# A change to a kernel

A Trainium2 kernel in Tile for eight cores. Each change is traced through the code before it is run; then its result is given, and at the end why.

## The inputs

From the reference program:

~~~python
D_MODEL = 1024
BATCH = 1
SEQ = 1024
DEPTH = 2
N_POOL_LAYERS = DEPTH // 2
N_ATTN_LAYERS = DEPTH - N_POOL_LAYERS
POOL_WINDOWS = (2, 4, 8, 16)
N_POOL_GROUPS = len(POOL_WINDOWS)
POOL_GROUP_DIM = D_MODEL // N_POOL_GROUPS
BRANCHES = ((128, 1), (512, 4), (2048, 16))
N_BRANCHES = len(BRANCHES)
HEAD_DIM = 64
N_HEADS = D_MODEL // HEAD_DIM
D_ATTN = N_HEADS * HEAD_DIM
ATTN_BLOCK = 128
D_FF = 2816
CONV_WIDTH = 3
EPS = 1e-6
ADA_SCALE = 0.5
kernel_name = "yoco_pool_dilated_alibi_hybrid"
_drawn_inputs = setup_float32
def setup_float32(seed: int = 0) -> dict:
    key = jax.random.key(0)
    ks = jax.random.split(key, 24)
    def nrm(k, shape, scale):
        return jax.random.normal(k, shape, jnp.float32) * scale
    D, F, G = D_MODEL, D_FF, N_BRANCHES
    return {
        "x": nrm(ks[0], (BATCH, SEQ, D), 1.0),
        "c": nrm(ks[1], (BATCH, D), 1.0),
        "ada_w": nrm(ks[2], (DEPTH, D, 6 * D), ADA_SCALE * D ** -0.5),
        "ada_b": nrm(ks[3], (DEPTH, 6 * D), 0.02),
        "norm1_g": 1.0 + nrm(ks[4], (DEPTH, D), 0.05),
        "norm2_g": 1.0 + nrm(ks[5], (DEPTH, D), 0.05),
        "pool_w_in": nrm(ks[6], (N_POOL_LAYERS, D, D), D ** -0.5),
        "pool_w_grp": nrm(ks[7], (N_POOL_LAYERS, N_POOL_GROUPS, POOL_GROUP_DIM, POOL_GROUP_DIM), POOL_GROUP_DIM ** -0.5),
        "pool_scale": 1.0 + nrm(ks[8], (N_POOL_LAYERS, D), 0.1),
        "pool_w_out": nrm(ks[9], (N_POOL_LAYERS, D, D), D ** -0.5),
        "kv_norm_g": 1.0 + nrm(ks[10], (D,), 0.05),
        "kv_ada_w": nrm(ks[11], (D, 2 * D), ADA_SCALE * D ** -0.5),
        "kv_ada_b": nrm(ks[12], (2 * D,), 0.02),
        "w_kv": nrm(ks[13], (D, 2 * G * D_ATTN), D ** -0.5),
        "attn_w_q": nrm(ks[14], (N_ATTN_LAYERS, D, G * D_ATTN), D ** -0.5),
        "attn_w_o": nrm(ks[15], (N_ATTN_LAYERS, D_ATTN, D), D_ATTN ** -0.5),
        "ffn_w_up": nrm(ks[16], (DEPTH, D, 2 * F), D ** -0.5),
        "ffn_conv_w": nrm(ks[17], (DEPTH, CONV_WIDTH, F), CONV_WIDTH ** -0.5),
        "ffn_conv_b": nrm(ks[18], (DEPTH, F), 0.02),
        "ffn_w_down": nrm(ks[19], (DEPTH, F, D), F ** -0.5),
        "final_g": 1.0 + nrm(ks[20], (D,), 0.05),
    }
def setup_float32(seed=0):
    import zlib
    import numpy as np
    out = dict(_drawn_inputs(seed))
    spreads = {}
    factors = {'norm1_g': 3.693, 'norm2_g': 2.726, 'kv_norm_g': 6.883, 'kv_ada_b': 8.0, 'ffn_conv_b': 8.0}
    for name, (base, spread) in spreads.items():
        noise = np.random.default_rng([zlib.crc32(name.encode()), seed]).standard_normal(out[name].shape)
        drawn = base * np.exp(spread * noise) if base else spread * noise
        out[name] = __import__('jax').numpy.asarray(drawn.astype(out[name].dtype))
    for name, factor in factors.items():
        out[name] = (out[name] * factor).astype(out[name].dtype)
    return out
def setup_inputs():
    return {k: jnp.asarray(v).astype(jnp.bfloat16) for k, v in setup_float32(0).items()}
~~~

## The kernel

This version passes the check below. Parts that the changes do not touch are left out, as marked.

~~~python
import math
import ml_dtypes
import numpy as np
import concourse.bass as bass
from concourse import mybir
BF = mybir.dt.bfloat16
FP = mybir.dt.float16
F32 = mybir.dt.float32
I32 = mybir.dt.int32
A = mybir.AluOpType
AF = mybir.ActivationFunctionType
AX = mybir.AxisListType
NCORE = 8
C = 8
FS = 352
FCH = (128, 128, 96)
DIL = (1, 4, 16)
WIN = (2, 4, 8, 16)
NEG = -1e30
HS = 64.0
def input_shard_spec():
    return {}
def _slopes():
    def pow2(m):
        start = 2.0 ** (-(2.0 ** -(math.log2(m) - 3)))
        return [start ** (i + 1) for i in range(m)]
    n = 48
    c = 2 ** math.floor(math.log2(n))
    s = np.asarray(pow2(c) + pow2(2 * c)[0::2][: n - c], dtype=np.float32)
    return (-np.sort(-s)).reshape(3, 16)
def _bias_table():
    sl = _slopes()
    out = np.full((NCORE, 128, 2, 3, 256), NEG, np.float32)
    q = np.arange(128)[:, None]
    k = np.arange(256)[None, :]
    d01 = q + 128 - k
    ok01 = (d01 >= 0) & (d01 <= 128)
# ... lines 38 to 41 left out
    for r in range(NCORE):
        for e in range(2):
            for b in range(3):
                d, ok = (d2, ok2) if b == 2 else (d01, ok01)
                bias = -sl[b, 2 * r + e] * (d * DIL[b]).astype(np.float32)
                out[r, :, e, b, :] = np.where(ok, bias, np.float32(NEG))
    return out.reshape(NCORE * 128, 2 * 3 * 256)
def _band_table():
    out = np.zeros((NCORE, 80, 2, 4, 64), np.float32)
    for r in range(NCORE):
        for h in range(2):
            t0 = 512 * h + 64 * r
            row_t = np.arange(t0 - 16, t0 + 64)
            for g, w in enumerate(WIN):
                for j in range(64):
                    t = t0 + j
                    cnt = min(t + 1, w)
                    m = (row_t >= 0) & (row_t <= t) & (row_t > t - w)
                    out[r, :, h, g, j] = m / cnt - (row_t == t)
    return out.reshape(NCORE * 80, 512).astype(np.float16)
def _unit_table():
    ident = np.eye(128, dtype=np.float32)
    ones = np.full((128, 128), 1.0 / 1024.0, np.float32)
    return np.concatenate([ident, ones], 1).astype(ml_dtypes.bfloat16)
def _sel_table():
    f = np.zeros((128, 4, 128), np.float32)
    ft = np.zeros((128, 4, 128), np.float32)
    for r in range(4):
        for i in range(128):
            p1 = 4 * (i % 32) + r
            f[i, r, p1] = 1.0
            ft[p1, r, i] = 1.0
    return np.concatenate([f.reshape(128, 512), ft.reshape(128, 512)], 1).astype(ml_dtypes.bfloat16)
def _mask_table():
    m = np.zeros((128, 2, 4), np.float32)
    for i in range(128):
        m[i, 0, i // 32] = 1.0
    m[:, 1] = -m[:, 0]
    return m.reshape(128, 8)
def kernel(tc, ins, outs):
    nc = tc.nc
    pid = nc.sync.partition_id()
    pidg = nc.gpsimd.partition_id()
    T_unit = nc.inline_tensor(_unit_table(), name="t_unit")
    T_sel = nc.inline_tensor(_sel_table(), name="t_sel")
    T_mask = nc.inline_tensor(_mask_table(), name="t_mask")
    T_band = nc.inline_tensor(_band_table(), name="t_band")
    T_bias = nc.inline_tensor(_bias_table(), name="t_bias")
    from contextlib import ExitStack
    with ExitStack() as st:
        P0 = st.enter_context(tc.sbuf_pool(name="p0", bufs=1))
        TM = st.enter_context(tc.sbuf_pool(name="tm", bufs=2))
        PS = st.enter_context(tc.psum_pool(name="ps", bufs=1))
        def T(shape, dt, name, pool=P0, **kw):
            kw.setdefault("tag", name)
            return pool.tile(shape, dt, name=name, **kw)
        def ps_mm(dt=F32, w=512):
            return PS.tile([128, w], dt, name="mm", tag="mm", bufs=4)
        def ps_tp(dt=BF):
            return PS.tile([128, 1024], dt, name="tp", tag="tp", bufs=2)
        def ps_s():
            return PS.tile([128, 512], F32, name="tp", tag="tp", bufs=2)
        def ps_o():
            return PS.tile([128, 512], F32, name="po", tag="po", bufs=2)
        E = mybir.EngineType
        V, S, PE, G = nc.vector, nc.scalar, nc.tensor, nc.gpsimd
        dma, dma2, dma3 = nc.sync.dma_start, nc.scalar.dma_start, nc.gpsimd.dma_start
        def behind(inst, *earlier):
            for e in earlier:
                tc.add_manual_dep(
                    inst.ins,
                    e.ins.name,
                    mybir.DependencyInfo(mybir.DependencyClass.Sync, mybir.DependencyReason.DATA),
                    reason="pace",
                )
            return inst
        gA = T([128, 8, 2], F32, "gA")
        gB = T([128, 8, 2], F32, "gB")
        gG = T([128, 8, 1], F32, "gG")
        gC = T([128, 8, 8], F32, "gC")
        ag = [T([128, 8, 512], FP, f"ag{h}") for h in range(2)]
        rs = [T([128, 8, 512], FP, f"rs{h}") for h in range(2)]
        fo = [t[:].bitcast(BF) for t in ag]
        ao = [T([128, 8, 64], FP, f"ao{h}") for h in range(2)]
        shared = [gA, gB, gG, gC, *ag, *rs, *ao]
        cc = st.enter_context(
            tc.collective(replica_groups=[list(range(8))], shared_outs=[t[:] for t in shared], sems=24)
        )
        sems = list(cc.sems)
        def xchg(dst, src, **pat):
            s = sems.pop()
            inc = cc.remote_dma_broadcast_einops(dst[:], src[:], remote_sem=s, **pat)
            cc.wait_inc(s, inc, acquire=[dst[:]])
        E1 = st.enter_context(ExitStack())
        EP = E1.enter_context(tc.sbuf_pool(name="ep", bufs=1))
        win = T([128, 8, 1024], BF, "win", EP)
        wa = T([128, 8, 256], BF, "wa", EP)
        xt = [T([80, 1024], BF, f"xt{h}", EP) for h in range(2)]
        crow = T([128, 8], BF, "crow", EP)
        brow = T([1, 1664], BF, "brow", EP)
        unit = T([128, 256], BF, "unit")
        ident, onesd = unit[:, 0:128], unit[:, 128:256]
        vrow = T([56, 128], BF, "vrow", EP)
        band = T([80, 2, 4, 64], FP, "band", EP)
        sel = T([128, 1024], BF, "sel")
        selF = sel[:, 0:512].rearrange("p (r i) -> p r i", r=4)
        selT = sel[:, 512:1024].rearrange("p (r i) -> p r i", r=4)
        ada = ins["ada_w"]
        ada0 = ada[0].rearrange("(p k) c -> p k c", p=128)
        ada1 = ada[1].rearrange("(p k) c -> p k c", p=128)
        kva = ins["kv_ada_w"].rearrange("(p k) c -> p k c", p=128)
        x = ins["x"][0]
        epsc = T([128, 1], F32, "epsc")
        V.memset(epsc[:], 1e-6)
        one1 = T([1, 1], FP, "one1")
        V.memset(one1[:], 1.0)
        warm = T([1, 1], F32, "warm")
        S.activation(out=warm[:], in_=one1[:], func=AF.Tanh)
        w_in = ins["pool_w_in"][0].rearrange("(k p) c -> p k c", p=128)
        def win_piece(q, g, kk):
            return q(out=win[:, 4 * kk : 4 * kk + 4, 256 * g : 256 * g + 256], in_=w_in[:, 4 * kk : 4 * kk + 4, 256 * g : 256 * g + 256])
        dma2(out=crow[:], in_=ins["c"][0].rearrange("(p k) -> p k", p=128))
        dma(out=wa[:], in_=ada0[:, :, bass.ds(pid * 256 + 1024, 256)])
        dma(out=brow[0:1, 0:256], in_=ins["ada_b"][0:1, bass.ds(pid * 256 + 1024, 256)])
        dma2(out=unit[:], in_=T_unit[:])
        dma2(out=vrow[0:16, :], in_=ins["norm1_g"].rearrange("l (k p) -> (l k) p", p=128))
        dma(out=xt[0][16:80, :], in_=x[bass.ds(pid * 64, 64), :])
        dma(out=xt[0][0:16, :], in_=x[bass.ds((pid * 64 + 1008) % 1024, 16), :])
        dma(out=xt[1][:], in_=x[bass.ds(pid * 64 + 496, 80), :])
        dma3(out=vrow[16:32, :], in_=ins["norm2_g"].rearrange("l (k p) -> (l k) p", p=128))
        for i, ap in enumerate([ins["pool_scale"][0], ins["kv_norm_g"], ins["final_g"]]):
            dma3(out=vrow[32 + 8 * i : 40 + 8 * i, :], in_=ap.rearrange("(k p) -> k p", p=128))
        dma(out=band[:].rearrange("p h g j -> p (h g j)"), in_=T_band[bass.ds(pid * 80, 80), :])
        winq = [win_piece(dma, g, kk) for g in range(4) for kk in range(2)]
        wgr = T([128, 4, 2, 256], BF, "wgr", EP)
        dma(out=wgr[:], in_=ins["pool_w_grp"][0].rearrange("g (k p) c -> p g k c", p=128))
        wout = T([128, 8, 1024], BF, "wout", EP)
        w_out = ins["pool_w_out"][0].rearrange("(k p) c -> p k c", p=128)
        dma(out=brow[0:1, 256:512], in_=ins["ada_b"][0:1, bass.ds(pid * 256 + 3072, 256)])
        dma(out=brow[0:1, 512:640], in_=ins["ada_b"][0:1, bass.ds(pid * 128 + 5120, 128)])
        wb = T([128, 8, 384], BF, "wb", EP)
        for i in range(4):
            if i == 2:
                dma(out=wb[:, :, 0:256], in_=ada0[:, :, bass.ds(pid * 256 + 3072, 256)])
            dma(out=wout[:, :, 256 * i : 256 * i + 256], in_=w_out[:, :, 256 * i : 256 * i + 256])
        wu, wd = [None, None], [None, None]
        def load_up(l):
            wu[l] = P0.tile([128, 8, 704], BF, name=f"wu{l}", tag="wu")
            up = ins["ffn_w_up"][l].rearrange("(k p) c -> p k c", p=128)
            return [
                dma(out=wu[l][:, 4 * kk : 4 * kk + 4, FS * half : FS * half + FS], in_=up[:, 4 * kk : 4 * kk + 4, bass.ds(pid * FS + 2816 * half, FS)])
                for half in range(2)
                for kk in range(2)
            ]
        def load_down(l):
            wd[l] = P0.tile([128, 3, 1024], BF, name=f"wd{l}", tag="wd")
            dn = ins["ffn_w_down"][l]
            return [dma(out=wd[l][0:m, ci, :], in_=dn[bass.ds(pid * FS + 128 * ci, m), :]) for ci, m in enumerate(FCH)]
        wbq = dma(out=wb[:, :, 256:384], in_=ada0[:, :, bass.ds(pid * 128 + 5120, 128)])
        wuq = load_up(0)
        crows = T([8, 352], BF, "crows", EP)
        for l in range(2):
            dma3(out=crows[4 * l : 4 * l + 3, :], in_=ins["ffn_conv_w"][l, :, bass.ds(pidg * FS, FS)])
            dma3(out=crows[4 * l + 3 : 4 * l + 4, :], in_=ins["ffn_conv_b"][l : l + 1, bass.ds(pidg * FS, FS)])
        wc = T([128, 8, 1024], BF, "wc", EP)
        w1 = load_down(0)
        dma3(out=brow[0:1, 640:1408], in_=ins["ada_b"][1:2, bass.ds(pidg * 768, 768)])
        dma3(out=brow[0:1, 1408:1664], in_=ins["kv_ada_b"][bass.ds(pidg * 256, 256)].unsqueeze(0))
        for kk in range(2):
            w1.append(dma(out=wc[:, 4 * kk : 4 * kk + 4, 0:768], in_=ada1[:, 4 * kk : 4 * kk + 4, bass.ds(pid * 768, 768)]))
        w1.append(dma(out=wc[:, :, 768:1024], in_=kva[:, :, bass.ds(pid * 256, 256)]))
        dma(out=sel[:], in_=T_sel[:])
        def matvec(w, n, boff, j0=0, out=None):
            ps = ps_mm() if out is None else out
            c0 = j0 if out is None else 0
            for j in range(j0, j0 + n):
                for k in range(8):
                    PE.matmul(ps[:, j - c0 : j - c0 + 1], lhsT=w[:, k, 128 * j : 128 * j + 128], rhs=cond[:, k : k + 1], start=(k == 0), stop=False)
                PE.matmul(ps[:, j - c0 : j - c0 + 1], lhsT=brow[0:1, boff + 128 * j : boff + 128 * j + 128], rhs=one1[:], start=False, stop=True)
            return ps
        def spread(ps, n, name, dst):
            src = T([128, n], F32, name + "s", EP)
            got = V.tensor_copy(src[:], ps[:, 0:n])
            xchg(dst, src, repeat="R p f -> S p R f")
            return got
        def modscale(g, sc, name):
            t = T([128, 8], F32, name)
            V.scalar_tensor_tensor(out=t[:], in0=sc, scalar=1.0, in1=g, op0=A.add, op1=A.mult)
            return t
        def root(out, v, scale=1.0):
            S.activation(out=out, in_=v, func=AF.Sqrt, scale=scale, bias=epsc[0 : out.shape[0], :])
            return V.reciprocal(out, out)
        def table(func):
            S.activation(out=warm[:], in_=one1[:], func=func)
        def b64(v):
            return v.unsqueeze(2).to_broadcast([128, 8, 64])
        def wide(v, name):
            t = T([128, 8, 64], FP, name)
            G.tensor_copy(t[:], b64(v))
            return t
        Xa = T([128, 8, 2, 64], F32, "Xa")
        X = [Xa[:, :, h, :] for h in range(2)]
        def stats(q, n):
            ps = ps_s()
            for k in range(8):
                PE.matmul(ps[:, 0:n], lhsT=onesd, rhs=q[:, k, :], start=(k == 0), stop=(k == 7))
            return ps
        def rstd(ps, n):
            y = T([128, n], F32, f"ny{n}", TM)
            root(y[:], ps[:, 0:n])
            return y
        def squares(Xv, n):
            q = T([128, 8, n], BF, f"nsq{n}", TM, bufs=1)
            S.activation(out=q[:], in_=Xv, func=AF.Square)
            return q
        def proj(w, rhs, gate, Xv, n, mid=None):
            q = T([128, 8, n], BF, f"nsq{n}", TM, bufs=1)
            for dc in range(8):
                if dc == 0 and mid:
                    mid()
                ps = ps_mm()
                for k in range(8):
                    PE.matmul(ps[:, 0:n], lhsT=w[:, k, 128 * dc : 128 * dc + 128], rhs=rhs(k), start=(k == 0), stop=(k == 7))
                V.scalar_tensor_tensor(out=Xv(dc), in0=ps[:, 0:n], scalar=gate[:, dc : dc + 1], in1=Xv(dc), op0=A.mult, op1=A.add)
                S.activation(out=q[:, dc, :], in_=Xv(dc), func=AF.Square)
            return q
        def normed(Xv, y, out, sc, sh, n=64):
            nk = out.shape[1]
            yb = y.unsqueeze(1).to_broadcast([128, nk, n])
            if sc is None:
                return V.tensor_tensor(out=out, in0=Xv, in1=yb, op=A.mult)
            t = T([128, 8, 64], FP, "nt1", TM, bufs=1)
            V.tensor_tensor(out=t[:, 0:nk, :], in0=Xv, in1=yb, op=A.mult)
            t2 = T([128, 8, 64], FP, "nt2", TM, bufs=1)
            V.tensor_tensor(out=t2[:, 0:nk, :], in0=t[:, 0:nk, :], in1=sc, op=A.mult)
            return V.tensor_tensor(out=out, in0=t2[:, 0:nk, :], in1=sh, op=A.add)
        def send_norm(h, y, sc, sh, cuts=1, t=None, which=None):
            t = T([128, 8, 64], FP, "snd", TM) if t is None else t
            nk = 8 // cuts
            for i in which or range(cuts):
                ks = slice(nk * i, nk * i + nk)
                last = normed(X[h][:, ks, :], y, t[:, ks, :], None if sc is None else sc[:, ks, :], None if sh is None else sh[:, ks, :])
                xchg(ag[h][:, :, 64 * nk * i : 64 * nk * i + 64 * nk], t[:, ks, :], repeat="R p k j -> S p R (k j)")
            return last
        busy = T([128, 512], BF, "busy", TM, tag="nt1", bufs=1)
        V.memset(busy[:], 0.0)
        def keep_busy(n):
            ps = ps_mm()
            for i in range(n):
                PE.matmul(ps[:], lhsT=busy[:, 0:128], rhs=busy[:], start=True, stop=True)
        st.enter_context(tc.manual_schedule(engines={E.PE, E.Activation, E.DVE}))
        cth = T([128, 8], F32, "cth", EP)
        S.activation(out=cth[:], in_=crow[:], func=AF.Tanh, scale=0.5)
        table(AF.Sqrt)
        chf = T([128, 8], F32, "chf", EP)
        V.tensor_scalar(out=chf[:], in0=crow[:], scalar1=0.5, scalar2=None, op0=A.mult)
        cond = T([128, 8], FP, "cond", EP)
        V.scalar_tensor_tensor(out=cond[:], in0=cth[:], scalar=1.0, in1=chf[:], op0=A.add, op1=A.mult)
        identh = T([128, 128], FP, "identh")
        V.tensor_copy(identh[:], ident)
        keep_busy(10)
        hp = T([128, 8, 4, 2, 64], FP, "hp", EP)
        junk = hp[0:80, 0:4].rearrange("p (u k) g h j -> p u (k g h j)", u=2)
        ssx = T([80, 2], F32, "ssx", EP)
        ps = matvec(wa, 2, 0)
        got = spread(ps, 2, "ma", gA)
        behind(winq[2], got)
        S.activation(out=junk[:, 0], in_=xt[0][:], func=AF.Square, accum_out=ssx[:, 0:1])
        V.tensor_tensor_reduce(out=junk[:, 1], in0=xt[1][:], in1=xt[1][:], scale=1.0, scalar=0.0, op0=A.mult, op1=A.add, accum_out=ssx[:, 1:2])
        tps = []
        for h in range(2):
            tp = ps_tp()
            for k in range(8):
                PE.transpose(tp[:, 80 * k : 80 * k + 80], xt[h][:, 128 * k : 128 * k + 128], ident[0:80, 0:80])
            tps.append(tp)
        pst = ps_o()
        PE.matmul(pst[:, 0:56], lhsT=vrow[:], rhs=ident[0:56, 0:56], start=True, stop=True)
        keep_busy(5)
        vc = T([128, 7, 8], F32, "vc")
# ... lines 321 to 323 left out
        xh = [T([80, 1024], FP, f"xh{h}", EP) for h in range(2)]
        V.tensor_scalar(out=xh[0][:], in0=xt[0][:], scalar1=rx[:, 0:1], scalar2=None, op0=A.mult)
        V.tensor_scalar(out=xh[1][:], in0=xt[1][:], scalar1=rx[:, 1:2], scalar2=None, op0=A.mult)
        n1g = [vc[:, 0], vc[:, 1]]
        n2g = [vc[:, 2], vc[:, 3]]
        pscale, kvg, fing = vc[:, 4], vc[:, 5], vc[:, 6]
        modA = T([128, 16], F32, "modA")
        V.tensor_copy(modA[:].rearrange("p (r j) -> p r j", j=2), gA[:])
        s1 = modscale(n1g[0], modA[:, 0:8], "s1_0")
        for k in range(8):
            ps = ps_mm()
            for h in range(2):
                PE.matmul(ps[:, 256 * h : 256 * h + 256], lhsT=xh[h][:, 128 * k : 128 * k + 128], rhs=band[:, h].rearrange("p g j -> p (g j)"), start=True, stop=True)
            o = hp[:, k].rearrange("p g h j -> p h g j")
            i = ps[:].rearrange("p (h g j) -> p h g j", h=2, g=4)
# ... lines 339 to 356 left out
        def pool_grp(g):
            ps = ps_mm()
            for dc in range(2):
                for k in range(2):
                    PE.matmul(ps[:, 128 * dc : 128 * dc + 128], lhsT=wgr[:, g, k, 128 * dc : 128 * dc + 128], rhs=pT[:, 2 * g + k, :], start=(k == 0), stop=(k == 1))
            V.tensor_tensor(out=yT[:, 2 * g : 2 * g + 2, :], in0=ps[:, 0:256].rearrange("p (k j) -> p k j", k=2), in1=pscale[:, 2 * g : 2 * g + 2].unsqueeze(2).to_broadcast([128, 2, 128]), op=A.mult)
# ... lines 363 to 381 left out
        V.tensor_tensor(out=xs0[:], in0=X[0], in1=b64(s2[:]), op=A.mult)
# ... lines 383 to 392 left out
        V.tensor_tensor(out=p1, in0=p1, in1=b64(modA[:, 8:16]), op=A.mult)
        V.tensor_tensor(out=X[1], in0=X[1], in1=p1, op=A.add)
# ... lines 395 to 406 left out
        class Ffn:
            def __init__(f, l, h, gate, np=1):
                f.l, f.h, f.gate, f.np = l, h, gate, np
                f.n = 64 // np
                f.silu = l == 0 or h == 1
                f.ps, f.y, f.sil = {}, {}, {}
                f.q, f.sq, f.st = {}, {}, {}
            def up(f, key, col, m):
                def half(i):
                    if i == 0:
                        f.ps[key] = ps_mm()
                    for k in range(4 * i, 4 * i + 4):
                        PE.matmul(f.ps[key][0:m, :].rearrange("p (r j) -> p r j", r=8), lhsT=wu[f.l][:, k, col : col + m], rhs=ag[f.h][:, :, 64 * k : 64 * k + 64], start=(k == 0), stop=(k == 7))
                return half
            def amm(f, ci, halves=(0, 1)):
                for i in halves:
                    f.up(ci, 128 * ci, FCH[ci])(i)
            def z(f, ci):
                m, c4, o, ps = FCH[ci], 4 * f.l, 512 * f.h, f.ps[ci]
                f.z2 = z2 = T([128, 512], FP, "z2", bufs=2)
                S.activation(out=z1[0:m, ci, o + 1 : o + 513], in_=ps[0:m, :], func=AF.Copy, scale=cv[0:m, ci, c4 + 1 : c4 + 2])
                S.activation(out=z0[0:m, ci, o + 2 : o + 514], in_=ps[0:m, :], func=AF.Copy, scale=cv[0:m, ci, c4 : c4 + 1])
                if f.silu:
                    S.activation(out=z2[0:m, :], in_=ps[0:m, :], func=AF.Identity, scale=cv[0:m, ci, c4 + 2 : c4 + 3], bias=cv[0:m, ci, c4 + 3 : c4 + 4])
            def add(f, ci):
                m, c4, o = FCH[ci], 4 * f.l, 512 * f.h
                if not f.silu:
                    V.tensor_scalar(out=f.z2[0:m, :], in0=f.ps[ci][0:m, :], scalar1=cv[0:m, ci, c4 + 2 : c4 + 3], scalar2=cv[0:m, ci, c4 + 3 : c4 + 4], op0=A.mult, op1=A.add)
                f.y[ci] = y = T([128, 512], FP, "cy", bufs=2)
                V.tensor_tensor(out=y[0:m, :], in0=f.z2[0:m, :], in1=z1[0:m, ci, o : o + 512], op=A.add)
                V.tensor_tensor(out=y[0:m, :], in0=y[0:m, :], in1=z0[0:m, ci, o : o + 512], op=A.add)
            def act(f, ci):
                m = FCH[ci]
                f.sil[ci] = T([128, 512], FP, f"sil{ci}")
                if f.silu:
                    S.activation(out=f.sil[ci][0:m, :], in_=f.y[ci][0:m, :], func=AF.Silu)
                else:
                    th = T([128, 512], FP, "cth2", bufs=2)
                    S.activation(out=th[0:m, :], in_=f.y[ci][0:m, :], func=AF.Tanh, scale=0.5)
                    V.scalar_tensor_tensor(out=f.sil[ci][0:m, :], in0=th[0:m, :], scalar=1.0, in1=f.y[ci][0:m, :], op0=A.add, op1=A.mult)
            def bmm(f, ci, halves=(0, 1)):
                for i in halves:
                    f.up(3 + ci, FS + 128 * ci, FCH[ci])(i)
            def hid(f, ci):
                m = FCH[ci]
                if ci == 0:
                    f.hd = T([128, 3, 512], FP, "hid", bufs=2)
                V.scalar_tensor_tensor(out=f.hd[0:m, ci, :], in0=f.ps[3 + ci][0:m, :], scalar=(1.0 if f.silu else 0.5) / HS, in1=f.sil[ci][0:m, :], op0=A.mult, op1=A.mult)
            def b(f, ci):
                f.bmm(ci)
                f.hid(ci)
            def piece(f, t, p):
                w = 512 // f.np
                return t[:].rearrange("p s f -> p (s f)").rearrange("p (u s f) -> p u s f", u=f.np, s=8)[:, p]
            def d(f, dc, p=0):
                if dc == 0 and p == 0:
                    f.snd = T([128, 8, 512], FP, "fsnd")
                n = f.n
                ps = ps_mm()
                for ci in range(3):
                    m = FCH[ci]
                    rhs = f.hd[0:m, ci, :].rearrange("p (s j) -> p s j", s=8)[:, :, n * p : n * p + n]
                    PE.matmul(ps[:, 0 : 8 * n].rearrange("p (s j) -> p s j", s=8), lhsT=wd[f.l][0:m, ci, 128 * dc : 128 * dc + 128], rhs=rhs, start=(ci == 0), stop=(ci == 2))
                o = f.piece(f.snd, p)[:, :, n * dc : n * dc + n]
                pv = ps[:, 0 : 8 * n].rearrange("p (s j) -> p s j", s=8)
                if (dc == 7 and f.np == 1) or (dc % 2 and f.np > 1 and p == 0):
                    f.last = V.tensor_scalar(out=o, in0=pv, scalar1=f.gate[:, dc : dc + 1], scalar2=None, op0=A.mult)
                else:
                    f.last = S.activation(out=o, in_=pv, func=AF.Copy, scale=f.gate[:, dc : dc + 1])
                if dc == 7:
                    xchg(f.piece(rs[f.h], p), f.piece(f.snd, p), rearrange="R p S f -> S p R f")
            def Xp(f, p):
                return X[f.h][:, :, f.n * p : f.n * p + f.n]
            def tree(f, p=0, on=V):
                r = f.piece(rs[f.h], p)
                on.tensor_tensor(out=r[:, 0:4, :], in0=r[:, 0:4, :], in1=r[:, 4:8, :], op=A.add)
                on.tensor_tensor(out=r[:, 0:2, :], in0=r[:, 0:2, :], in1=r[:, 2:4, :], op=A.add)
                on.tensor_tensor(out=r[:, 0, :], in0=r[:, 0, :], in1=r[:, 1, :], op=A.add)
            def t1(f, p=0, on=V):
                f.tree(p, on)
                f.resid(p)
            def resid(f, p=0):
                r = f.piece(rs[f.h], p)
                V.scalar_tensor_tensor(out=f.Xp(p), in0=r[:, 0, :].rearrange("p (k j) -> p k j", k=8), scalar=HS, in1=f.Xp(p), op0=A.mult, op1=A.add)
            def t2(f, p=0):
                f.sq[p] = squares(f.Xp(p), f.n)
            def t3(f, p=0):
                f.st[p] = stats(f.sq[p], f.n)
            def t4(f):
                f.ry = rstd(f.st[0], 64)
            def t5(f):
                return send_norm(f.h, f.ry[:], None, None)
# ... lines 499 to 531 left out
        got = spread(psc, 8, "mc", gC)
# ... lines 533 to 557 left out
        LP = E2.enter_context(tc.sbuf_pool(name="lp", bufs=1, reuse_waits="tile"))
# ... lines 559 to 565 left out
        sq = ins["attn_w_q"][0].rearrange("(k p) (g c) -> p k g c", p=128, c=1024)
        skv = ins["w_kv"].rearrange("(k p) (g c) -> p k g c", p=128, c=1024)
        wqkv = []
        for dst, src, o in ((wqr, sq, 0), (wk, skv, 0), (wv, skv, 3)):
# ... lines 570 to 583 left out
        def fold_bias():
            ps = ps_mm()
            for b in range(3):
                for k in range(8):
                    PE.matmul(ps[:, b : b + 1], lhsT=wqr[:, k, 128 * b : 128 * b + 128], rhs=shq[:, k : k + 1], start=(k == 0), stop=(k == 7))
            V.tensor_scalar(out=bq[:], in0=ps[:, 0:3], scalar1=0.125, scalar2=None, op0=A.mult)
        def fold_scale():
            for k in range(8):
                V.tensor_scalar(out=wq[:, k, :], in0=wqr[:, k, :], scalar1=sq1[:, k : k + 1], scalar2=None, op0=A.mult)
        def perm(ap, b):
            if b == 0:
                return ap
            return ap.rearrange("p (i r) -> p r i", r=4)
        class Qkv:
            def __init__(s, h):
                s.h = h
                s.ps = {}
                s.hk_ = rs[h]
            def hk(s, ks):
                for k in ks:
                    V.tensor_scalar(out=s.hk_[:, k, :].rearrange("p (r j) -> p r j", r=8), in0=ag[s.h][:, :, 64 * k : 64 * k + 64], scalar1=skv1[:, k : k + 1], scalar2=modK[:, k : k + 1], op0=A.mult, op1=A.add)
            def mm(s, key, halves=(0, 1)):
                h = s.h
                kind, b = key[0], int(key[1])
                for i in halves:
                    if i == 0:
                        s.ps[key] = ps_mm()
                    ps = s.ps[key]
                    ks = range(4 * i, 4 * i + 4)
                    if kind == "q":
                        for k in ks:
                            PE.matmul(ps[:].rearrange("p (r j) -> p r j", r=8), lhsT=wq[:, k, 128 * b : 128 * b + 128], rhs=ag[h][:, :, 64 * k : 64 * k + 64], start=(k == 0), stop=(k == 7))
                    elif kind == "k":
                        for k in ks:
                            PE.matmul(ps[:], lhsT=wk[:, k, 128 * b : 128 * b + 128], rhs=s.hk_[:, k, :], start=(k == 0), stop=(k == 7))
                    elif b == 0:
                        for t in range(2 * i, 2 * i + 2):
                            for k in range(8):
                                PE.matmul(ps[:, 128 * t : 128 * t + 128], lhsT=s.hk_[:, k, 128 * t : 128 * t + 128], rhs=wv[:, k, 0:128], start=(k == 0), stop=(k == 7))
                    else:
                        for k in range(8):
                            PE.matmul(ps[:, 256 * i : 256 * i + 256], lhsT=s.hk_[:, k, 2 * (b - 1) + i :: 4], rhs=wv[:, k, 128:384], start=(k == 0), stop=(k == 7))
            def ev(s, key):
                h, ps = s.h, s.ps[key]
                kind, b = key[0], int(key[1])
                if kind == "q":
                    o = qT[h][b][:]
                    if b:
                        o = o.rearrange("p (r i) -> p r i", r=4)
                    S.activation(out=o, in_=perm(ps[:], b), func=AF.Identity, bias=bq[:, b : b + 1])
                elif kind == "k":
                    o = k12[b - 1][:, :, h, :] if b else k0[:, 512 * h : 512 * h + 512]
                    S.copy(o, perm(ps[:], b))
                elif b == 0:
                    S.copy(vv[:, 0, 4 * h : 4 * h + 4, :], ps[:].rearrange("p (t c) -> p t c", t=4))
                else:
                    t0 = 4 * h + 2 * (b - 1)
                    S.copy(vv[:, 1:3, t0 : t0 + 2, :], ps[:].rearrange("p (t b c) -> p b t c", t=2, b=2))
            def __call__(s, key):
                s.mm(key)
                s.ev(key)
        class Attn:
            def __init__(s, h):
                s.h = h
                s.mx = T([128, 3, 2, 4], F32, "mx", TM)
                s.sm = T([128, 3, 2, 4], F32, "sm", TM)
                s.sb, s.nm, s.mn, s.pf, s.pr, s.tp, s.pt, s.po = {}, {}, {}, {}, {}, {}, {}, {}
            def prev(s, b, t):
                return s.h == 1 or (b == 0 and t > 0)
            def S(s, e, b):
                h = s.h
                s.sb[e, b] = T([128, 4, 256], F32, f"sb{b}", LP, bufs=2)
                for t2 in range(2):
                    ps = ps_mm()
                    todo = []
                    for u_ in range(2):
                        t = 2 * t2 + u_
                        lo = 0 if s.prev(b, t) else 128
                        if b == 0:
                            gcur = 512 * h + 128 * t
                            kk = k0[64 * e : 64 * e + 64, gcur - 128 + lo : gcur + 128]
                        elif h == 1:
                            kk = k12[b - 1][64 * e : 64 * e + 64, t, :, :].rearrange("p a k -> p (a k)")
                        else:
                            kk = k12[b - 1][64 * e : 64 * e + 64, t, 0, :]
                        so = ps[:, 256 * u_ + lo : 256 * u_ + 256]
                        PE.matmul(so, lhsT=qT[h][b][64 * e : 64 * e + 64, 128 * t : 128 * t + 128], rhs=kk, start=True, stop=True)
                        todo.append((t, lo, so))
                    for t, lo, so in todo:
                        V.tensor_tensor_reduce(out=s.sb[e, b][:, t, lo:256], in0=so, in1=btab[:, e, b, lo:256], scale=1.0, scalar=-3e38, op0=A.add, op1=A.max, accum_out=s.mx[:, b, e, t : t + 1])
            def spread4(s, src, dt, name):
                xp = T([128, 4, 4], dt, name, TM)
                V.tensor_tensor(out=xp[:], in0=src.unsqueeze(2).to_broadcast([128, 4, 4]), in1=mtab[:, 0].unsqueeze(1).to_broadcast([128, 4, 4]), op=A.mult)
                return xp
            def to_natural(s, xp):
                pf = ps_s()
                for t in range(4):
                    PE.matmul(pf[:, 0:4], lhsT=selF[:, t, :], rhs=xp[:, t, :], start=(t == 0), stop=(t == 3))
                return pf[:, 0:4]
            def ma(s, e):
                m12 = T([128, 4], F32, "m12", TM)
                V.tensor_tensor(out=m12[:], in0=s.mx[:, 1, e], in1=s.mx[:, 2, e], op=A.max)
                s.mn[e] = s.spread4(m12[:], BF, "xp")
            def mp(s, e):
                pf = s.to_natural(s.mn[e])
                s.mn[e] = mn = T([128, 4], BF, "mn", TM)
                V.tensor_tensor(out=mn[:], in0=s.mx[:, 0, e], in1=pf, op=A.max)
            def mb(s, e):
                mn = s.mn[e]
                pb = ps_s()
                for t in range(4):
                    PE.matmul(pb[:, 4 * t : 4 * t + 4], lhsT=selT[:, t, :], rhs=mn[:], start=True, stop=True)
                tm = T([128, 4, 4], F32, "tmk", TM)
                V.tensor_tensor(out=tm[:], in0=pb[:, 0:16].rearrange("p (x g) -> p x g", x=4), in1=mtab[:, 1].unsqueeze(1).to_broadcast([128, 4, 4]), op=A.mult)
                nm = T([128, 2, 4], F32, f"nm{e}", TM)
                V.tensor_reduce(out=nm[:, 1, :], in_=tm[:], axis=AX.X, op=A.add)
                V.tensor_scalar(out=nm[:, 0, :], in0=mn[:], scalar1=-1.0, scalar2=None, op0=A.mult)
                s.nm[e] = nm
            def ex(s, e, b):
                s.pr[e, b] = pr = T([128, 4, 256], FP, "pr", LP, bufs=2)
                for t in range(4):
                    lo = 0 if s.prev(b, t) else 128
                    S.activation(out=pr[:, t, lo:256], in_=s.sb[e, b][:, t, lo:256], func=AF.Exp, bias=s.nm[e][:, min(b, 1), t : t + 1], accum_out=s.sm[:, b, e, t : t + 1])
            def tr(s, e, b):
                tp = ps_tp(FP)
                for t in range(4):
                    for kk in range(0 if s.prev(b, t) else 1, 2):
                        c = 256 * t + 128 * kk
                        PE.transpose(tp[:, c : c + 128], s.pr[e, b][:, t, 128 * kk : 128 * kk + 128], identh[:])
                s.pt[e, b] = pt = T([128, 4, 256], FP, "pt", LP, bufs=2)
                tv = tp[:].rearrange("p (t k) -> p t k", t=4)
                if s.h == 1:
                    V.tensor_copy(pt[:], tv)
                else:
                    V.tensor_copy(pt[:, :, 128:256], tv[:, :, 128:256])
                    if b == 0:
                        V.tensor_copy(pt[:, 1:4, 0:128], tv[:, 1:4, 0:128])
            def pv(s, e, b, first, last):
                h = s.h
                if first:
                    s.po[e] = ps_o()
                po = s.po[e]
                for t in range(4):
                    oap = po[:, 128 * t : 128 * t + 128] if b == 0 else po[:, t::4]
                    for kk in range(0 if s.prev(b, t) else 1, 2):
                        gi = 4 * h + t if kk else (4 * h + t - 1 if b == 0 else t)
                        f = first and t == 0 and kk == (0 if s.prev(b, t) else 1)
                        PE.matmul(oap, lhsT=vv[:, b, gi, :], rhs=s.pt[e, b][:, t, 128 * kk : 128 * kk + 128], start=f, stop=(last and t == 3 and kk == 1), skip_group_check=True)
            def r1a(s, e):
                s12 = T([128, 4], F32, "s12", TM)
                V.tensor_tensor(out=s12[:], in0=s.sm[:, 1, e], in1=s.sm[:, 2, e], op=A.add)
                s.pf[e] = s.spread4(s12[:], FP, "xs")
            def r1p(s, e):
                s.pf[e] = s.to_natural(s.pf[e])
            def r1b(s, e):
                if e == 0:
                    s.rb = T([128, 4, 2, 64], FP, "rb", TM, bufs=1)
                tot = T([128, 4], F32, "tot", TM)
                V.tensor_tensor(out=tot[:], in0=s.sm[:, 0, e], in1=s.pf[e], op=A.add)
                V.reciprocal(tot[:], tot[:])
                V.tensor_copy(s.rb[:, :, e, :], tot[:].unsqueeze(2).to_broadcast([128, 4, 64]))
            def r2(s):
                ps = ps_mm()
                for t in range(4):
                    PE.matmul(ps[:, 128 * t : 128 * t + 128], lhsT=s.rb[:, t].rearrange("p e d -> p (e d)"), rhs=identh[:], start=True, stop=True)
                rec = T([128, 512], FP, "rec", TM, tag="nt2", bufs=1)
                S.copy(rec[:], ps[:])
                snd = T([128, 512], FP, "osnd", TM, tag="snd")
                for e in range(2):
                    u0 = 64 * e
                    V.tensor_tensor(out=snd[u0 : u0 + 64, :], in0=s.po[e][u0 : u0 + 64, :], in1=rec[u0 : u0 + 64, :], op=A.mult)
                xchg(ao[s.h], snd[:].rearrange("p (s j) -> p s j", s=8), rearrange="R p S f -> S p R f")
            def o1(s):
                h = s.h
                s.q = proj(wo, lambda k: ao[h][:, k, :], modC[:, 16:24], lambda dc: X[h][:, dc, :], 64)
            def o2(s):
                s.st = stats(s.q, 64)
            def o3a(s):
                s.ry = T([128, 64], F32, "ny64", TM)
                S.activation(out=s.ry[:], in_=s.st[:, 0:64], func=AF.Sqrt, bias=epsc[:])
            def o3(s, cuts=(0, 1)):
                if 0 in cuts:
                    V.reciprocal(s.ry[:], s.ry[:])
                    s.snd = T([128, 8, 64], FP, "snd", TM)
                for i in cuts:
                    send_norm(s.h, s.ry[:], s21w, sh21w, 2, s.snd, (i,))
        fold_bias()
        sq1 = modscale(n1g[1], modC[:, 8:16], "s1_1")
        V.tensor_scalar(out=sq1[:], in0=sq1[:], scalar1=0.125, scalar2=None, op0=A.mult)
        skv1 = modscale(kvg, modK[:, 8:16], "s_kv")
        s21 = modscale(n2g[1], modC[:, 32:40], "s2_1")
        fold_scale()
        kv0, kv1 = Qkv(0), Qkv(1)
        at0, at1 = Attn(0), Attn(1)
        s21w, sh21w = wide(s21[:], "s2w"), wide(modC[:, 24:32], "sh2w")
        for i in range(8):
            if i >= 3 and i < 7:
                kv0.hk([2 * i - 6, 2 * i - 5])
            f1.d(i)
        behind(wo_q[2], f1.last)
        kv0("k0")
        kv0("q0")
# ... lines 786 to 796 left out
        kv0.ev("q2")
        f1.t3()
        kv0.mm("v0", [0])
        at0.S(0, 2)
        at0.ma(0)
        f1.t4()
        sent1 = f1.t5()
        behind(w4[0], sent1)
        table(AF.Exp)
        kv0.mm("v0", [1])
        kv0.ev("v0")
        at0.mp(0)
        kv0.mm("v1", [0])
        at0.mb(0)
        at0.ex(0, 0)
        at0.S(1, 0)
        kv0.mm("v1", [1])
        kv0.ev("v1")
        at0.S(1, 1)
        kv0.mm("v2", [0])
        at0.ex(0, 1)
        at0.S(1, 2)
        at0.ma(1)
        at0.tr(0, 0)
        kv0.mm("v2", [1])
        kv0.ev("v2")
        at0.mp(1)
        at0.ex(0, 2)
        kv1.mm("q0", [0])
        at0.mb(1)
        at0.pv(0, 0, True, False)
        at0.tr(0, 1)
        kv1.hk(range(0, 4))
        kv1.mm("q0", [1])
        kv1.ev("q0")
        at0.ex(1, 0)
        at0.pv(0, 1, False, False)
        at0.tr(0, 2)
        kv1.hk(range(4, 8))
        kv1.mm("k0", [0])
        at0.ex(1, 1)
        at0.pv(0, 2, False, True)
        at0.r1a(0)
        kv1.mm("k0", [1])
        kv1.ev("k0")
        at0.tr(1, 0)
        at0.ex(1, 2)
        table(AF.Sqrt)
        kv1.mm("q1", [0])
        at0.r1p(0)
        at0.pv(1, 0, True, False)
        at0.tr(1, 1)
        at0.r1b(0)
        kv1.mm("q1", [1])
        kv1.ev("q1")
        at1.S(0, 0)
        at0.pv(1, 1, False, False)
        at0.tr(1, 2)
        at0.r1a(1)
        kv1.mm("k1", [0])
        at0.pv(1, 2, False, True)
        at1.S(1, 0)
        kv1.mm("k1", [1])
        kv1.ev("k1")
        at0.r1p(1)
        at0.r1b(1)
        kv1.mm("q2", [0])
        at0.r2()
        at1.S(0, 1)
        kv1.mm("q2", [1])
        kv1.ev("q2")
        kv1.mm("k2", [0])
        at1.S(1, 1)
        kv1.mm("k2", [1])
        kv1.ev("k2")
        at0.o1()
        kv1.mm("v0", [0])
        at0.o2()
        at1.S(0, 2)
        at1.ma(0)
        kv1.mm("v0", [1])
        kv1.ev("v0")
        at0.o3a()
        table(AF.Exp)
        kv1.mm("v1", [0])
        at1.S(1, 2)
        at1.ma(1)
        at1.mp(0)
        at0.o3((0,))
        kv1.mm("v1", [1])
        kv1.ev("v1")
        at1.mb(0)
        at1.ex(0, 0)
        at1.mp(1)
        kv1.mm("v2", [0])
        kv1.mm("v2", [1])
        at1.mb(1)
        kv1.ev("v2")
        at1.ex(0, 1)
        at0.o3((1,))
        at1.tr(0, 0)
        at1.ex(0, 2)
        at1.pv(0, 0, True, False)
        at1.tr(0, 1)
        at1.ex(1, 0)
        g0 = Ffn(1, 0, modC[:, 40:48])
        g1 = Ffn(1, 1, modC[:, 40:48], 2)
        g0.amm(0, [0])
        at1.pv(0, 1, False, False)
        at1.tr(0, 2)
        g0.amm(0, [1])
        at1.r1a(0)
        g0.z(0)
        at1.ex(1, 1)
        at1.pv(0, 2, False, True)
        at1.tr(1, 0)
        g0.add(0)
        g0.amm(1)
        at1.r1p(0)
        at1.r1b(0)
        g0.act(0)
        g0.z(1)
        at1.ex(1, 2)
        at1.pv(1, 0, True, False)
        at1.tr(1, 1)
        g0.add(1)
        g0.amm(2)
        g0.act(1)
        g0.z(2)
        at1.r1a(1)
        at1.pv(1, 1, False, False)
        at1.tr(1, 2)
        g0.bmm(0, [0])
        at1.r1p(1)
        at1.r1b(1)
        g0.add(2)
        g0.bmm(0, [1])
        at1.pv(1, 2, False, True)
        at1.r2()
        g0.hid(0)
        g0.act(2)
        g0.bmm(1)
        g0.hid(1)
        g0.bmm(2)
        g0.hid(2)
        table(AF.Sqrt)
        at1.o1()
        g0.d(0)
        at1.o2()
        at1.o3a()
        at1.o3()
        table(AF.Silu)
        for i in range(1, 8):
            g0.d(i)
        def fin1(y, h, p, n, cuts=1):
            tp = ps_tp(FP)
            w = 8 * n
            per = 128 // n
            for k in range(8):
                b, c = k // (8 // per), k % (8 // per)
                PE.transpose(tp[n * b : n * b + n, 128 * c : 128 * c + 128], y[:, k, :], identh[:])
            fs = T([128, w], BF, f"fs{n}", TM, bufs=1 if n == 64 else 2)
            if n == 64:
                V.tensor_copy(fs[:], tp[:, 0:w])
            else:
                S.copy(fs[:], tp[:, 0:w])
            dst = fo[h] if n == 64 else fo[h].rearrange("p s f -> p (s f)").rearrange("p (u s f) -> p u s f", u=64 // n, s=8)[:, p]
            for i in range(cuts):
                u = slice(128 // cuts * i, 128 // cuts * (i + 1))
                xchg(dst[u], fs[u], repeat="R p f -> S p R f")
            return dst
        def store(dst, h, p, n, *after):
            per = 128 // n
            cw = 1024 // per
            for b in range(per):
                row = outs[0][0, 512 * h : 512 * h + 512, cw * b : cw * b + cw].rearrange("(r j) d -> j r d", j=64)[n * p : n * p + n]
                behind(dma(out=row, in_=dst[n * b : n * b + n]), *(after[b] if after else ()))
        g1.amm(0)
        g1.z(0)
        g1.add(0)
        g1.amm(1)
        g1.z(1)
        g1.act(0)
        g0.t1()
        g1.add(1)
        g1.amm(2)
        g1.z(2)
        g1.act(1)
        g0.t2()
        g1.add(2)
        g1.act(2)
        table(AF.Sqrt)
        y0 = T([128, 8, 64], FP, "fy", TM, tag="snd")
        t0 = T([128, 8, 64], FP, "nt1", TM, bufs=1)
        g1.bmm(0)
        g1.hid(0)
        V.tensor_tensor(out=t0[:], in0=X[0], in1=b64(fing), op=A.mult)
        g1.bmm(1)
        g0.t3()
        g0.t4()
        g1.hid(1)
        V.tensor_tensor(out=y0[:], in0=t0[:], in1=g0.ry[:].unsqueeze(1).to_broadcast([128, 8, 64]), op=A.mult)
        g1.bmm(2)
        g1.hid(2)
        for i in range(2):
            g1.d(i, 0)
        dst0 = fin1(y0, 0, 0, 64)
        for i in range(2, 8):
            g1.d(i, 0)
        for i in range(8):
            g1.d(i, 1)
        store(dst0, 0, 0, 64, (), (g1.last,))
        def head(p):
            if p == 0:
                g1.tree(p)
            g1.resid(p)
            g1.t2(p)
            xf = T([128, 8, 32], F32, "xf", TM, tag=f"nt{p + 1}", bufs=1)
            V.tensor_tensor(out=xf[:], in0=g1.Xp(p), in1=fing.unsqueeze(2).to_broadcast([128, 8, 32]), op=A.mult)
            g1.t3(p)
            return xf
        def norm(p, xf):
            sd = rstd(g1.st[p], 32)
            y = T([128, 8, 32], FP, "fy2", TM)
            V.tensor_tensor(out=y[:], in0=xf[:], in1=sd[:].unsqueeze(1).to_broadcast([128, 8, 32]), op=A.mult)
            return y
        y = norm(0, head(0))
        g1.tree(1)
        dst = fin1(y, 1, 0, 32)
        store(dst, 1, 0, 32)
        y = norm(1, head(1))
        dst = fin1(y, 1, 1, 32, 2)
        store(dst, 1, 1, 32)
~~~

## The check

Each version is built for the chip and then run in the instruction-level simulator with its race detector on. The run must end, and the outputs must be finite and agree with the reference within bounds. A version can fail by a data race, a semaphore race, a deadlock, NaN or inf, wrong values, a read of memory that it has not written, or a refusal by the build. The simulator fills memory that was never written with NaN and refuses most reads of bytes that still belong to an earlier tile. Tile gives a tile its slot at its first write; tiles of one tag take their slots in the order in which the code first writes them, while other ready work may be reordered; a deadlock over slots is found when the kernel is built. The race detector takes semaphore waits and drains, with what follows from them, as order. Queue order serves between TensorE's matmuls and transposes, except in the row-tile case below; on another engine it does not order a compute instruction's write after an earlier compute instruction's read, whatever the distance. It also counts as data races, when nothing orders them, two engines on one PSUM bank and 32-partition quadrant, reads included; two matmuls from different row tiles of one tiling mode into one bank and quadrant; and two Pool instructions in which different Q7 cores both read or both write the same 16 partitions, the cores being counted from each operand's start partition. A wait on an engine's compute instruction covers its earlier compute instructions. Most reads of SBUF or PSUM bytes last written under another tensor's name are refused, padding included.

## Change 1, to the kernel above

~~~diff
--- before.py
+++ after.py
@@ -125,7 +125,7 @@
         ao = [T([128, 8, 64], FP, f"ao{h}") for h in range(2)]
         shared = [gA, gB, gG, gC, *ag, *rs, *ao]
         cc = st.enter_context(
-            tc.collective(replica_groups=[list(range(8))], shared_outs=[t[:] for t in shared], sems=24)
+            tc.collective(replica_groups=[list(range(8))], shared_outs=[t[:] for t in shared], sems=26)
         )
         sems = list(cc.sems)
         def xchg(dst, src, **pat):
@@ -841,7 +841,6 @@
         kv1.ev("k0")
         at0.tr(1, 0)
         at0.ex(1, 2)
-        table(AF.Sqrt)
         kv1.mm("q1", [0])
         at0.r1p(0)
         at0.pv(1, 0, True, False)
@@ -858,13 +857,14 @@
         at1.S(1, 0)
         kv1.mm("k1", [1])
         kv1.ev("k1")
+        table(AF.Sqrt)
         at0.r1p(1)
         at0.r1b(1)
         kv1.mm("q2", [0])
         at0.r2()
-        at1.S(0, 1)
         kv1.mm("q2", [1])
         kv1.ev("q2")
+        at1.S(0, 1)
         kv1.mm("k2", [0])
         at1.S(1, 1)
         kv1.mm("k2", [1])
@@ -879,22 +879,22 @@
         at0.o3a()
         table(AF.Exp)
         kv1.mm("v1", [0])
+        at1.mp(0)
         at1.S(1, 2)
-        at1.ma(1)
-        at1.mp(0)
-        at0.o3((0,))
+        at1.mb(0)
+        at1.ex(0, 0)
         kv1.mm("v1", [1])
         kv1.ev("v1")
-        at1.mb(0)
-        at1.ex(0, 0)
+        at1.ma(1)
+        at0.o3((0,))
         at1.mp(1)
         kv1.mm("v2", [0])
         kv1.mm("v2", [1])
         at1.mb(1)
         kv1.ev("v2")
         at1.ex(0, 1)
+        at1.tr(0, 0)
         at0.o3((1,))
-        at1.tr(0, 0)
         at1.ex(0, 2)
         at1.pv(0, 0, True, False)
         at1.tr(0, 1)
@@ -948,23 +948,44 @@
         table(AF.Silu)
         for i in range(1, 8):
             g0.d(i)
-        def fin1(y, h, p, n, cuts=1):
-            tp = ps_tp(FP)
-            w = 8 * n
-            per = 128 // n
-            for k in range(8):
-                b, c = k // (8 // per), k % (8 // per)
-                PE.transpose(tp[n * b : n * b + n, 128 * c : 128 * c + 128], y[:, k, :], identh[:])
-            fs = T([128, w], BF, f"fs{n}", TM, bufs=1 if n == 64 else 2)
-            if n == 64:
-                V.tensor_copy(fs[:], tp[:, 0:w])
-            else:
-                S.copy(fs[:], tp[:, 0:w])
-            dst = fo[h] if n == 64 else fo[h].rearrange("p s f -> p (s f)").rearrange("p (u s f) -> p u s f", u=64 // n, s=8)[:, p]
-            for i in range(cuts):
-                u = slice(128 // cuts * i, 128 // cuts * (i + 1))
-                xchg(dst[u], fs[u], repeat="R p f -> S p R f")
-            return dst
+        fingh = T([128, 8], F32, "fingh")
+        V.tensor_scalar(out=fingh[:], in0=fing, scalar1=1.0 / HS, scalar2=None, op0=A.mult)
+        epsh = T([128, 1], F32, "epsh")
+        V.memset(epsh[:], 1e-6 / (HS * HS))
+        class Final:
+            def __init__(s, f, p, tag):
+                s.f, s.p, s.n, s.tag = f, p, f.n, tag
+            def gain(s):
+                n = s.n
+                s.xf = T([128, 8, n], FP, "xf", TM, tag=s.tag, bufs=1)
+                V.tensor_tensor(out=s.xf[:], in0=s.f.Xp(s.p), in1=fingh[:].unsqueeze(2).to_broadcast([128, 8, n]), op=A.mult)
+            def stat(s):
+                s.st = ps_s()
+                q = s.f.sq[s.p]
+                for k in range(8):
+                    lhsT = q[:, k, :].unsqueeze(1).to_broadcast([128, 128 // s.n, s.n])
+                    PE.matmul(s.st[:, 0:1], lhsT=lhsT, rhs=onesd[:, 0:1], start=(k == 0), stop=(k == 7))
+            def turn(s):
+                n = s.n
+                s.tp = ps_tp(FP)
+                for k in range(8):
+                    b, c = k // (n // 16), k % (n // 16)
+                    PE.transpose(s.tp[n * b : n * b + n, 128 * c : 128 * c + 128], s.xf[:, k, :], identh[:])
+            def rstd(s):
+                s.sd = T([128, 1], F32, "fsd", TM)
+                S.activation(out=s.sd[:], in_=s.st[:, 0:1], func=AF.Sqrt, scale=1.0 / (HS * HS), bias=epsh[:])
+                V.reciprocal(s.sd[:], s.sd[:])
+            def send(s, cuts=1):
+                n, h, w = s.n, s.f.h, 8 * s.n
+                fs = T([128, w], BF, f"fs{n}", TM, bufs=1 if n == 64 else 2)
+                if n == 64:
+                    s.got = V.tensor_scalar(out=fs[:], in0=s.tp[:, 0:w], scalar1=s.sd[:], scalar2=None, op0=A.mult)
+                else:
+                    s.got = S.activation(out=fs[:], in_=s.tp[:, 0:w], func=AF.Copy, scale=s.sd[:])
+                s.dst = fo[h] if n == 64 else fo[h].rearrange("p s f -> p (s f)").rearrange("p (u s f) -> p u s f", u=64 // n, s=8)[:, s.p]
+                for i in range(cuts):
+                    u = slice(128 // cuts * i, 128 // cuts * (i + 1))
+                    xchg(s.dst[u], fs[u], repeat="R p f -> S p R f")
         def store(dst, h, p, n, *after):
             per = 128 // n
             cw = 1024 // per
@@ -986,44 +1007,36 @@
         g1.add(2)
         g1.act(2)
         table(AF.Sqrt)
-        y0 = T([128, 8, 64], FP, "fy", TM, tag="snd")
-        t0 = T([128, 8, 64], FP, "nt1", TM, bufs=1)
+        fin0 = Final(g0, 0, "nt1")
         g1.bmm(0)
         g1.hid(0)
-        V.tensor_tensor(out=t0[:], in0=X[0], in1=b64(fing), op=A.mult)
+        fin0.gain()
+        fin0.stat()
         g1.bmm(1)
-        g0.t3()
-        g0.t4()
+        fin0.turn()
         g1.hid(1)
-        V.tensor_tensor(out=y0[:], in0=t0[:], in1=g0.ry[:].unsqueeze(1).to_broadcast([128, 8, 64]), op=A.mult)
+        fin0.rstd()
+        fin0.send()
         g1.bmm(2)
         g1.hid(2)
-        for i in range(2):
-            g1.d(i, 0)
-        dst0 = fin1(y0, 0, 0, 64)
-        for i in range(2, 8):
+        for i in range(8):
             g1.d(i, 0)
         for i in range(8):
             g1.d(i, 1)
-        store(dst0, 0, 0, 64, (), (g1.last,))
-        def head(p):
+        fins = [Final(g1, p, f"nt{p + 1}") for p in range(2)]
+        p1last = g1.last
+        for p, f in enumerate(fins):
             if p == 0:
                 g1.tree(p)
             g1.resid(p)
             g1.t2(p)
-            xf = T([128, 8, 32], F32, "xf", TM, tag=f"nt{p + 1}", bufs=1)
-            V.tensor_tensor(out=xf[:], in0=g1.Xp(p), in1=fing.unsqueeze(2).to_broadcast([128, 8, 32]), op=A.mult)
-            g1.t3(p)
-            return xf
-        def norm(p, xf):
-            sd = rstd(g1.st[p], 32)
-            y = T([128, 8, 32], FP, "fy2", TM)
-            V.tensor_tensor(out=y[:], in0=xf[:], in1=sd[:].unsqueeze(1).to_broadcast([128, 8, 32]), op=A.mult)
-            return y
-        y = norm(0, head(0))
-        g1.tree(1)
-        dst = fin1(y, 1, 0, 32)
-        store(dst, 1, 0, 32)
-        y = norm(1, head(1))
-        dst = fin1(y, 1, 1, 32, 2)
-        store(dst, 1, 1, 32)
+            f.gain()
+            f.stat()
+            f.turn()
+            f.rstd()
+            if p == 0:
+                g1.tree(1)
+            f.send(1 + p)
+            if p == 0:
+                store(fin0.dst, 0, 0, 64, (), (p1last,))
+            store(f.dst, 1, p, 32)
~~~

### Trace

1. Hunks in order.
 - `sems=24` becomes `sems=26`: two more remote semaphores in the list that `xchg` pops.
 - `table(AF.Sqrt)` moves from after `at0.ex(1, 2)` to after `kv1.ev("k1")`: tile `warm`, ACT.
 - `at1.S(0, 1)` moves behind `kv1.ev("q2")`: tag `mm`, tag `sb1`.
 - `at1.mp(0)`, `mb(0)`, `ex(0, 0)` move up around `S(1, 2)`; `ma(1)` and `o3((0,))` move down: tags `tp`, `mm`, `xp`, `mn`.
 - `at1.tr(0, 0)` moves before `o3((1,))`.
 - `fin1` is replaced by `fingh`, `epsh` and `Final`: tags `nt1`, `nt2`, `tp`, `fsd`, `fs64`, `fs32`.
 - The tail uses `Final`; `store` of half 0 moves into the loop.

2. Semaphores. Is the number of exchanges changed? The old tail made 1 (`fin1(y0,...)`) + 1 + 2 (`cuts=2`). The new one makes `fin0.send()` = 1, then `f.send(1 + p)` = 1 and 2. Four in each, and each still pops its own semaphore. Two entries stay unused; the Trainium skill's overview gives 256 per core, so two more are a small claim.

3. The moved `table(AF.Sqrt)`. It writes `warm`, which only ACT writes. The next Sqrt is `at0.o3a()`, after it; the last Exp before it is `at0.ex(1, 2)`. Only table load time depends on it.

4. Moved `at1.S(0, 1)`. It reads `qT[1][1]` and `k12[0]`, written by `ev("q1")` and `ev("k1")`, both earlier. Can the four `mm` slots jam? Allocations are q2, r2, then two S tiles. `S.copy(rec[:], ps[:])` frees r2 and `ev("q2")` frees q2, both ahead of S now; S frees its own on DVE. No wait points forward.

5. The softmax reorder, e = 0 and 1. `ma(0)` stays earlier, so `mp(0)` has its `xp`. PE order is v1[0], four selF matmuls, S(1,2) matmuls, four selT matmuls, v1[1]. DVE order is mp max, S(1,2) reduces, mb, ma(1), o3 half, mp(1). ACT order is ex(0,0), ev v1. Does ACT's `ex(0, 0)` ahead of `ev("v1")` block PE? While it waits for `mb(0)`, `mm` holds v1 and two S tiles, three of four, and S tiles are freed by DVE reduces ahead of mb. `tp` holds the mp tile and the mb tile, and `at0.s.st` was already consumed by `o3a` on ACT before. `ma(1)` follows `S(1, 2)` and precedes `mp(1)`, so `mx[:, 2, 1]` is written. No cycle.

6. `pr` slots for the earlier `ex(0, 0)`: its two predecessors are at0 (1,1) and (1,2), transposed by `at0.tr(1, 1)` and `at0.tr(1, 2)` far earlier on PE. `at1.tr(0, 0)` needs `ex(0, 0)`, already issued. Its DVE copy now sits before `o3((1,))`, which only delays that send; the two o3 exchanges keep their order, the same on every core.

7. New constants. `fing` is `vc[:, 6]`, [128, 8], written long before. `fingh` and `epsh` are DVE writes with their own P0 tags, tens of bytes, while `fy2` and `ny32` disappear. `xf` in `nt1` is 8·64·2 = 1024 bytes, the size of the existing `nt1` tile; the n = 32 ones are 512. Space does not grow materially.

8. Arithmetic. `xf` = X·fing/64. `sd` = 1/sqrt(ms/4096 + 1e-6/4096) = 64/sqrt(ms + 1e-6). The product is X·fing·rstd, as before. Range: the old half 0 already held X·fing in fp16, and division by 64 lowers it; fp16 subnormal spacing 6e-8·64 is about 4e-6, harmless.

9. `stat`. For n = 64, `lhsT` is `q[:, k, :]` broadcast to [128, 2, 64]; for n = 32, [128, 4, 32]. Output row n·b + j is the sum over partitions of q[p,k,j]/1024, accumulated for k = 0..7 into column 0 with `start` at 0 only. `turn` puts token j at partition n·b + j: k = 0 gives b 0, c 0; k = 5 with n = 64 gives b 1, c 1; k = 7 with n = 32 gives b 3, c 1. Rows agree, so `sd[:]` is the right per-partition scalar. All 128 rows and 512 (or 256) columns that `send` reads are written.

10. Is that stationary operand legal? Dim 0 steps one partition, later dims are steps inside a partition, one of them 0; the Trainium skill's SBUF page describes operands as start plus step/count pairs, and counts a multi-dimensional stationary operand among those measured. Both operands are bf16 and there are 128 columns. Whether the builder takes a repeated three-dimensional `lhsT` is not shown elsewhere in the printed code, whose `r2` flattens its own. This remains a residual risk of a refusal.

11. Who writes `sq`? `g0.t2()` sets `g0.sq[0]` before `g1.act(2)`; `g1.t2(p)` precedes `f.stat()`. The `nsq32` single slot: p = 1's squares wait for p = 0's `stat`, already issued on PE. `nt1`: `fins[0].xf` waits for `fin0.turn`, earlier on PE. `tp`: each Final takes st then tp, freed by `rstd` and `send` before the next Final's.

12. Cross-engine order at fin0. PE: bmm0, stat, bmm1, turn, bmm2. DVE: hid0, gain, hid1, reciprocal, send, hid2. ACT: squares, Sqrt. `turn` needs gain, which needs only hid0 (bmm0); send needs turn. It closes without a loop. ACT reads st's bank while PE may write tp's other bank: no collision.

13. Remote write into `fo[0]`, which aliases `ag[0]`. It is issued earlier now; may a peer still be reading `ag[0]` in `g0.bmm`? The data sent derives from X[0] after `g0.t1`, which needs `rs[0]` from all eight cores, and each core sends that after `d(7)`, which consumes `hd` from its own bmm. The order holds through data. The same chain covers `fo[1]`, since both pieces of `g1.d` follow all of `g1.bmm`.

14. `send` operands: DVE reads fp16 PSUM with an F32 [128, 1] scalar, writes bf16 SBUF; ACT Copy with an AP scale is the form used in `z`. The moved `store` uses `fin0.dst`, and `p1last` is the ACT activation of `d(7, 1)`, taken before the loop. `tree(1)` precedes `resid(1)` on DVE; its piece was sent before the loop on every core.

15. Weighing. No ordering, slot or arithmetic fault stands. The riskiest new access is the broadcast `lhsT` in `stat`, whose columns match `s.tp[n * b : n * b + n, ...]`; a builder refusal of it is the main alternative. The forecast is a pass.

Verdict before the run: it passes the check (chance of passing: 80 in 100).

### Result

The version was refused by the build.

~~~text
AssertionError: matmul: the stationary operand (lhsT) lowers to [[512, 128], [0, 2], [1, 64]], which must be a [K, M] pattern with exactly one free dimension (got 3 dims including the partition dim); slice or rearrange lhsT so its free dims merge (the compiler back end: "RHS AP can only have one free dimension")
~~~

## Trying a fix

Step 10 named this access only as a residual risk; the build refuses it. In `[[512, 128], [0, 2], [1, 64]]`, 512 is one partition's row of `nsq64` (8·64), 128 the partitions, `[0, 2]` the repeat made by `.unsqueeze(1).to_broadcast(...)` in `stat`, `[1, 64]` the tokens. A step of 0 cannot merge with a step of 1, so two free dimensions remain. `fin0` meets it first; n = 32 would lower to `[0, 4], [1, 32]`. A repair must still put each token's sum on rows n·b + j. One matmul group per b, with `q[:, k, :]` stationary and its output at row n·b, does so without an extra tile or copy, and uses the output rows that `turn` uses. No other printed `lhsT` carries a repeat.

~~~diff
--- before.py
+++ after.py
@@ -963,7 +963,7 @@
                 s.st = ps_s()
                 q = s.f.sq[s.p]
-                for k in range(8):
-                    lhsT = q[:, k, :].unsqueeze(1).to_broadcast([128, 128 // s.n, s.n])
-                    PE.matmul(s.st[:, 0:1], lhsT=lhsT, rhs=onesd[:, 0:1], start=(k == 0), stop=(k == 7))
+                for b in range(128 // s.n):
+                    for k in range(8):
+                        PE.matmul(s.st[s.n * b : s.n * b + s.n, 0:1], lhsT=q[:, k, :], rhs=onesd[:, 0:1], start=(k == 0), stop=(k == 7))
             def turn(s):
                 n = s.n
~~~

Each `lhsT` now has one free dimension. Groups start at rows 0 and 64, or 0, 32, 64 and 96, so each `start` clears only its own quadrants, and each group ends before the next begins. All operands span 128 input partitions, so no second row tile arises. The matmuls grow from 8 to 16 or 32 per `stat`, without new slots or space. The remaining risk is a fault in the reordered tail or softmax that the refusal hid; it looks small. Chance of passing: 87 in 100.

The patched version passed the check.

The run confirms that the build takes the one-free-dimension operand and that the check finds no second fault; the patched version was not run on a chip. The patch cures the fault for the check, adds no ordering and keeps the whole change. It gives up only the single group of eight matmuls: each `stat` now issues 16 or 32. The printed code shows no other place to mend. The reordered lines passed only together, so no hunk is proven alone.

## Why change 1 failed

The rule that decides the case is the builder's: a matmul's stationary operand is a [K, M] pattern with one free dimension after merging. The rule comes from the message. Before the change the mean squares came from `stats`, where `onesd` was stationary and `q[:, k, :]` was moving, so neither operand had a repeat and the rule was never touched.

On a chip. The build refuses this version, so no program exists and nothing reaches a chip.

The trace in hindsight. Step 10 reached the deciding line and asked the right question, "Is that stationary operand legal?", then left it as "a residual risk of a refusal". It leaned on the SBUF page's start plus step/count pairs and on the stationary operands measured there. Such a measurement shows what the chip does with a pattern, not that the builder accepts a repeated dimension in `lhsT`.

The printed code pointed the other way. Every other printed `lhsT` is a slice with one free dimension, except in `r2`, which flattens its own to one with `rearrange("p e d -> p (e d)")`; the step noted this and gave it little weight. In the printed matmuls, patterns with more free dimensions appear only on `rhs` and the output, as in `up`. That supports strong suspicion, not certainty.

Step 9's row arithmetic holds, and the patched version keeps it: row n·b + j still receives token j's sum. Step 7's sizes hold; it only leaves out `fsd`, a new [128, 1] F32 tile in `TM`. The patch leaves the schedule edits of steps 3 to 6 untouched, and the patched version passed with them.

To carry over. When a change gives a matmul a new stationary operand, write out its step/count pairs and merge them. If more than one free dimension remains in `lhsT`, whether a broadcast or a slice left it, this builder refuses it, `perf_mode=DoubleRow` apart.
